# A change to a kernel

A Trainium2 kernel in raw Bass. Each change is traced through the code before it is run; then its result is given, and at the end why.

## The inputs

From the reference program:

~~~python
D_MODEL = 2048
BATCH = 1
SEQ = 256
DEPTH = 2
CHUNK = 64
Q_BLOCK = 128
N_A = DEPTH // 2
N_B = DEPTH - N_A
PLE_DIM = 256
RMS_EPS = 1e-6
NEG_INF = -1e30
SB_HEAD_DIM = 128
SB_HEADS = D_MODEL // SB_HEAD_DIM
SB_WIDTH = SB_HEADS * SB_HEAD_DIM
QK_NOPE_DIM = 128
QK_ROPE_DIM = 64
V_HEAD_DIM = 128
MLA_HEADS = D_MODEL // V_HEAD_DIM
Q_LORA_RANK = D_MODEL // 4
KV_LORA_RANK = D_MODEL // 4
MLA_WIDTH = MLA_HEADS * V_HEAD_DIM
QK_HEAD_DIM = QK_NOPE_DIM + QK_ROPE_DIM
ROPE_THETA = 10000.0
DEPTH_2 = 1
MIX_WIDTH = D_MODEL
ATTN_WIDTH = MIX_WIDTH // 2
CONV_WIDTH = MIX_WIDTH - ATTN_WIDTH
N_HEADS = 8
HEAD_DIM = ATTN_WIDTH // N_HEADS
QK_DIM = HEAD_DIM // 2
CONV_K = 3
D_FF = ((8 * D_MODEL + 3 * 256 - 1) // (3 * 256)) * 256
N_BUCKETS = 32
MAX_DISTANCE = 128
NORM_EPS = 1e-6
SUBLN_EPS = 1e-5
IN_COLS = 3 * ATTN_WIDTH + 3 * CONV_WIDTH
_drawn_inputs = setup_inputs
def setup_inputs(seed=0):
    out = dict(first_inputs(seed))
    for name, value in second_inputs(seed + 1).items():
        if name != "x":
            out[name + "_2"] = value
    return out
def setup_inputs(seed=0):
    import zlib
    import numpy as np
    out = dict(_drawn_inputs(seed))
    spreads = {}
    factors = {'lambda_q2_2': 8.0,
     'lambda_k2_2': 8.0,
     'subln_gain_2': 31.068,
     'conv_norm_gain_2': 22.538,
     'norm_ffn_post_2': 2.675,
     'lambda_q1_2': 64.0,
     'lambda_k1_2': 8.0}
    for name, (base, spread) in spreads.items():
        noise = np.random.default_rng([zlib.crc32(name.encode()), seed]).standard_normal(out[name].shape)
        drawn = base * np.exp(spread * noise) if base else spread * noise
        out[name] = __import__('jax').numpy.asarray(drawn.astype(out[name].dtype))
    for name, factor in factors.items():
        out[name] = (out[name] * factor).astype(out[name].dtype)
    return out
~~~

## The kernel

This version passes the check below. Parts that the changes do not touch are left out, as marked.

~~~python
import itertools
import math
from collections import deque
from contextlib import ExitStack
from dataclasses import dataclass, field
import numpy as np
import concourse.bass as bass
from concourse import mybir
F32 = mybir.dt.float32
F32R = mybir.dt.float32r
BF16 = mybir.dt.bfloat16
ALU = mybir.AluOpType
ACT = mybir.ActivationFunctionType
AX = mybir.AxisListType
P = 128
S = 256
D = 2048
KD = D // P
ROWS = [("pre0", 16), ("pre1", 16), ("mixpre", 16), ("post0", 16), ("post1", 16), ("kv", 16), ("mixpost", 16),
        ("ffnpre", 16), ("ffnpost", 16), ("ckv", 4), ("cq", 4), ("cw0", 8), ("cw1", 8), ("cw2", 8), ("cn", 8),
        ("sub", 1)]
GCOL = {n: sum(r for _, r in ROWS[:i]) for i, (n, r) in enumerate(ROWS)}
NROW2 = sum(r for _, r in ROWS) - P
NRAW = 3
NSPL = 4
AHEAD = 4
NEAR = 9
CH = 1024
CONST = ["ident", "tri", "ones", "perm", "mask", "cos", "sin", "negones"]
CW = {"cos": 256, "sin": 256}
NCST = sum(CW.get(n, P) for n in CONST)
OUTB = ((0, 4), (4, 4), (8, 4), (12, 2), (14, 2))
OUTB2 = ((0, 4), (4, 2), (6, 4), (10, 4), (14, 2))
RESB = ((0, 1), (1, 1)) + tuple((c, 2) for c in range(2, KD, 2))
YPARTS = ((0, 0, 1024), (0, 1024, 2048), (1, 0, 1024), (1, 1024, 1536), (1, 1536, 2048))
APART = (("mixpost", 7),)
XPARTS = ((0, 2), (2, 4), (4, 6), (6, 8), (8, 12), (12, 16))
QBLOCKS_B = ((0, slice(0, P)), (P, slice(P, 384)))
FIRST = (("x", 0), ("w", 0), ("x", 1), ("w", 1), ("w", 2), ("x", 2), ("x", 3))
QBLOCKS = ((0, P), (P, 384))
class Signals:
    def __init__(self):
        self.count, self.when, self.final = {}, {}, False
    def begin(self, final):
        self.count, self.final = {}, final
    def ev(self, sem, *names, by=1):
        n = self.count.get(sem, 0) + by
        self.count[sem] = n
        for name in names:
            self.when[name] = (sem, n)
        return sem, by
    def now(self, sem):
        return sem, self.count.get(sem, 0)
    def at(self, *name):
        return self.when[name] if self.final else None
class Waits:
    def __init__(self, e):
        self.e, self.seen = e, {}
    def wait_ge(self, *tokens):
        for token in tokens:
            if token is not None and self.seen.get(token[0], 0) < token[1]:
                self.seen[token[0]] = token[1]
                self.e.wait_ge(*token)
class Blank:
    def _none(self, *a, **kw):
        return self
# ... lines 67 to 102 left out
    def pairs(self):
        return (self.nt + 1) // 2
    def width(self, p):
        return min(2, self.nt - 2 * p)
class Plan:
    def __init__(self):
        self.steps, self.made = [], set()
        self.fg, self.bg = deque(), deque()
        self.groups, self.chunks = {}, []
        self.bank = {}
        self.ring = 0
        self.split = self.split_lo = 0
    def put(self, kind, *args, makes=()):
        self.steps.append((kind, *args))
        self.made.update(makes)
# ... lines 118 to 130 left out
    def drain(self, queue):
        while queue:
            self.turn(queue)
    def need(self, name):
        while name not in self.made:
            if not self.fg and not self.bg:
                raise ValueError(f"nothing makes {name}")
            self.turn(self.fg)
            if name not in self.made:
                self.turn(self.bg)
    def take(self, n):
        b = self.ring
        self.ring = (b + n) % 6
        return [(b + i) % 6 for i in range(n)]
    def splits(self, upto, lag=1):
        while self.split <= min(upto, self.total - 1):
            self.put("split_hi", self.split)
            self.split += 1
        while self.split_lo <= min(upto - lag, self.total - 1):
            self.put("split_lo", self.split_lo)
            self.split_lo += 1
    def begin(self, g, banks=None):
        nb = 2 if g.natural else (g.nt + 1) // 2 * (1 if g.one else 2)
        g.banks = banks or self.take(nb)
        g.bank_war = {b: self.bank.get(b) for b in g.banks}
        if g.name in self.groups:
            raise ValueError(f"two groups named {g.name}")
        self.groups[g.name] = g
    def feed(self, g):
        ci = g.fed
        ks = g.kts[ci:ci + (1 if ci < g.ones else g.per)]
        g.fed += len(ks)
        w = g.nt * P
        if g.view:
            parts = [p for j, k in enumerate(ks) for p in g.view(j, k)]
        else:
            parts = [(0, len(ks) * w, g.src[ks[0] * P:(ks[-1] + 1) * P, g.c0:g.c0 + w]
                      .rearrange("(c p) n -> p c n", p=P))]
        i = len(self.chunks)
        self.chunks.append((parts, len(ks) * w))
        g.chunks.append(i)
        if i < NEAR:
            self.splits(i + 1, 0)
        else:
            self.splits(i + min(AHEAD - 1, 2 + (i - NEAR) // 2))
        for k in ks:
            self.need((*g.x, k))
        self.put("chunk", i, g.name, ci, ks, 0)
        self.turn(self.bg)
        self.put("chunk", i, g.name, ci, ks, 1)
        self.turn(self.fg)
        self.turn(self.bg)
    def rest(self, g):
        while g.fed < len(g.kts):
            self.feed(g)
    def dense(self, g, banks=None):
        self.begin(g, banks)
        self.rest(g)
    def evict(self, g):
        kind = "nat" if g.natural else "tmp" if g.tmp else "evict"
        self.put(kind, g.name)
        for b in g.banks:
            self.bank[b] = ("free", g.name, 0 if g.natural else g.banks.index(b) // (1 if g.one else 2))
    def last_chunk(self):
        return ("used", len(self.chunks) - 1)
def build(nc, a, cst, onehot, gains, lams, out):
    ctx = ExitStack()
    with ctx:
        BASE = 16512
        pos = [BASE]
        def at_(name, shape, dt, off):
            return nc.alloc_sbuf_tensor_at(name, shape, dt, offset=off)
        def sb(name, shape, dt=F32):
            n = int(np.prod(shape[1:])) * (2 if dt == BF16 else 4)
            t = at_(name, shape, dt, pos[0])
            pos[0] += (n + 31) // 32 * 32
            return t
        xT = sb("xT", [P, KD, S])
        H = sb("H", [P, KD, 2 * S], F32R)
        R1 = pos[0]
        O = at_("O", [P, KD, 2 * S], F32R, R1)
        SL = [R1 + 32768 + 18432 * s for s in range(2)]
# ... lines 213 to 217 left out
        T = at_("T", [P, KD, S], F32, SL[0])
        PP = at_("PP", [P, KD, S], F32, SL[1])
        RAWL = {"ckv": at_("RAWL0", [P, 4, S], F32, SL[1]), "cq": at_("RAWL1", [P, 4, S], F32, SL[0])}
        GC = at_("GC", [P, 4, S], F32, SL[0] + 12288)
        CT = [at_(f"CT{m}", [P, 4, S], F32, SL[1 - m] + 12288 * (1 - m)) for m in range(2)]
        XNAT = at_("XNAT", [P, 2, D], F32, BASE + 16384)
        GROW = at_("GROW", [P, D], F32, BASE + 32768)
        ACTS = at_("ACTS", [P, 24, 2 * S], F32R, R1)
        T2 = at_("T2", [P, 2, D], F32, R1 + 49152)
        SG = at_("SG", [P, 4, S], F32, R1 + 65536)
        XN = at_("XN", [P, 2, D], F32, SL[0])
        GN = at_("GN", [P, 2, P], F32, SL[1])
        OH = at_("OH", [32, 384], F32, SL[1] + 1024)
        RB = at_("RB", [32, 8], F32, SL[1] + 2560)
        MR = at_("MR", [1, 384], F32, SL[1] + 2592)
        BV = at_("BV", [8, 384], F32, SL[1] + 4128)
        LM = at_("LM", [1, 4, 64], F32, SL[1] + 5664)
        LP = at_("LP", [1, 2, 64], F32, SL[1] + 6688)
        LS = at_("LS", [1, 8], F32, SL[1] + 7200)
        NG = at_("NG", [P, 2, P], F32, SL[1] + 7232)
        pos[0] = R1 + 69632
        L1 = pos[0]
        CKV = sb("CKV", [P, 4, 2 * S], F32R)
        CQ = sb("CQ", [P, 4, 2 * S], F32R)
        RT = at_("RT", [P, 8, S], F32, L1)
        KRAW = at_("KRAW", [P, KD, 64], F32, L1 + 12288)
        KR = sb("KR", [P, S])
        PN = sb("PN", [P, 2, S])
        RAW = sb("RAW", [P, NRAW, CH])
        WH = sb("WH", [P, NSPL, CH], F32R)
        WL = sb("WL", [P, NSPL, CH], F32R)
        CS = sb("CS", [P, NCST])
# ... lines 250 to 255 left out
        GAIN = sb("GAIN", [P, 256])
        NLAM = sb("NLAM", [P, 3])
        EPS = sb("EPS", [P, 1])
        TMP = [sb(f"TMP{i}", [P, 2, S]) for i in range(2)]
        SQ = sb("SQ", [P, 2, S])
        ACC = sb("ACC", [P, 2, S])
        RSX = sb("RSX", [P, S])
        RS = sb("RS", [P, S])
        RC = sb("RC", [P, 2])
# ... lines 265 to 268 left out
        SUMS = sb("SUMS", [P, 2, P], F32R)
        RV, RW = SQ[:, 0, :], SQ[:, 1, :]
        SM = sb("SM", [P, 16])
        TMPG = [sb(f"TMPG{i}", [P, 2, S]) for i in range(2)]
        if pos[0] > 229344:
            raise ValueError(f"SBUF over by {pos[0] - 229344}")
        ps = ctx.enter_context(nc.psum_tensor("ps", [P, 8, 512], F32))
        bvd = nc.dram_tensor("bvd", (8, 384), F32, kind="Internal").ap()
        def sem(name):
            return ctx.enter_context(nc.semaphore(name))
        dense_done, turned, summed_sq, attended = sem("dense_done"), sem("turned"), sem("summed_sq"), sem("attended")
        hi_ready, copied, x_high, squared, act_att = (sem(n) for n in ("hi_ready", "copied", "x_high", "squared",
                                                                      "act_att"))
# ... lines 282 to 289 left out
        ev, at, now = sig.ev, sig.at, sig.now
        def gain(name, c, n=1):
            return GAIN[:, GCOL[name] + c:GCOL[name] + c + n]
        def bc(ap, n=2):
            return ap.unsqueeze(1).broadcast_to([P, n, ap.shape[-1]])
        def backwards(ap):
            dims = [list(d) for d in ap.ap]
            step, n = dims[-1]
            return bass.AP(ap.tensor, ap.offset + step * (n - 1), dims[:-1] + [[-step, n]])
        def twice(ap):
            return ap.rearrange("p (a b c) -> p a b c", a=8, b=2)
        def shared(i):
            k0 = 8 * groups["kr"].chunks.index(i)
            return KRAW[:, k0:k0 + 8, :].unsqueeze(2).broadcast_to([P, 8, 2, 64])
        def halves(ap):
            return ap.rearrange("p (b n) -> p b n", b=2)
        def goal(g, p):
            if g.tmp:
                return TMPG[g.tmp0 + p][:, :, :]
            dst = g.dst[:, 2 * p:2 * p + g.width(p), :]
            return backwards(dst) if g.back else dst
        def blocks_of(norm):
            return OUTB2 if norm == "mixpost" else OUTB
        def apart_block(norm):
            i = LASTSQ[norm]
            return next(f"out2_{n_}" for n_, (t0, _) in enumerate(blocks_of(norm)) if t0 == 2 * i)
        def tiles(t, c):
            return t[:, c:c + 2, :]
        LASTSQ = {"pre0": 7, "post0": 7, "kv": 7, "ckv": 1, "cq": 1, "post1": 7, "mixpre": 7, "conv": 3,
                  "mixpost": 7, "ffnpre": 7}
        NDIM = {"ckv": 512, "cq": 512, "conv": 1024}
        def xbank(c):
            return 7 if c == 1 else 4 + c // 2 % 2
        def ordered(total):
            pl = Plan()
            pl.total = total
            K16 = list(range(KD))
            def task(*units):
                return deque(u if isinstance(u, tuple) else (None, u) for u in units)
            def do(kind, *args, makes=(), frees=(), bank=()):
                def unit():
                    pl.put(kind, *args, *[pl.bank.get(b) for b in bank], makes=makes)
                    for b, name in frees:
                        pl.bank[b] = name
                return unit
            def both(*units):
                def unit():
                    for u in units:
                        u()
                return unit
            def xfetch(c):
                b = xbank(c)
                return do("xfetch", c, bank=sorted({b, xbank(c + 1)}),
                          frees=[(xbank(c + j), ("xcopy", c + j)) for j in range(2)])
            def xgain(c, n=2):
                return do("xgain", c, n, makes=[("h0", c + j) for j in range(n)])
            def square(norm, i):
                return do("square", norm, i, makes=[("sq", norm, i)])
            def addsq(norm, i):
                return do("addsq", norm, i)
            def rstd(norm, cols=False, b=6):
                units = [do("ones", norm, b, bank=[b], frees=[(b, ("rs", norm))]), do("rstd", norm, b,
                                                                                      makes=[("rs", norm)])]
                return units
            def rcols(norm):
                return do("rcols", norm, bank=[7], frees=[(7, ("rc", norm))], makes=[("rc", norm)])
# ... lines 356 to 378 left out
            def att_a(p):
                h0 = 2 * p
                pause = [None] if p == 7 else [None, None]
                return task(
                    do("a_scores", p, bank=[6, 7]), do("a_exp", p), None, do("a_soft", p), do("a_split", p), None, None,
                    do("a_cum", p), *pause,
                    do("a_pv", p, makes=[("pv", "A", p)]),
                    (("g", "A", p // 2), do("gated", "A", p, frees=[(6, ("ogate", "A", p)), (7, ("ogate", "A", p))])),
                    do("gated_low", "A", p, makes=[("o0", h0), ("o0", h0 + 1)]))
            w = a["w_in_a"][0]
            h = ("h0",)
            def head(name, c0, dst, war, **kw):
                g = Group(name, w, c0, 4, K16, H, h, dst=dst, war=war, **kw)
                pl.dense(g)
                if g.natural:
                    pl.need(("rc", "pre0"))
                pl.evict(g)
# ... lines 396 to 416 left out
            def outproj(name, src, kts, xs, x, dst, norm):
                gs = [Group(f"{name}{n_}", src, P * t0, nt, kts, xs, x, per=8 // nt, dst=dst[:, t0:t0 + nt, :],
                            lead=n_ == 1, solo=(norm, t0 // 2) in APART) for n_, (t0, nt) in enumerate(blocks_of(norm))]
                for n_, (t0, nt) in enumerate(blocks_of(norm)):
# ... lines 421 to 439 left out
                    for i in range(t0 // 2, (t0 + nt) // 2):
# ... lines 441 to 443 left out
                        if (norm, i) not in APART:
                            pl.put("tgain", norm, i)
            def residual(norm, war, made):
                units = []
                for n_, (c, n) in enumerate(RESB):
                    u = [do("res", norm, c, n, war)]
                    if n_:
                        c0, n0 = RESB[n_ - 1]
                        u.append(do("res_low", norm, c0, n0, makes=[(*made, c0 + q) for q in range(n0)]))
                    units.append(both(*u))
                units.append(do("res_low", norm, KD - 2, 2, makes=[(*made, KD - 2), (*made, KD - 1)]))
                return units
# ... lines 456 to 460 left out
                def pp(m, banks=None):
                    g = Group(f"pp{l}_{m}", wpp, 512 * m, 4, [0, 1], CQ, ("ptile", l), dst=PP[:, 4 * m:4 * m + 4, :],
                              war=(("pv", "AB"[l], 7),), one=True)
                    pl.dense(g, banks)
                    return g
# ... lines 466 to 481 left out
                def gated(m):
                    if m:
                        pl.evict(gates[m])
                    pl.put("sigm", l, m)
                    made = [[(nextnorm, 4 * m + 2 * n_ + q) for q in range(2)] for n_ in range(2)]
                    war = pl.o_read if l else pl.h_read
                    pl.fg.append(task(do("gupd", l, m), do("next", l, m, 0, war, makes=made[0]),
                                      do("next", l, m, 1, war, makes=[*made[1], ("next", l, m, 1)])))
# ... lines 490 to 506 left out
            wait_next = (("next", 0, 3, 1), None)
            pl.bg.append(task(wait_next, None, both(*rstd("kv")), None, None, None, rcols("kv")))
            pl.fg.append(task(*[do("hb", c, pl.xs_read, makes=[("hb", c), ("hb", c + 1)]) for c in range(0, KD, 2)]))
            def latent(name, src, xs, x, war):
# ... lines 511 to 536 left out
            def att_b(p):
                h0 = 2 * p
                j = p // 2
                return task(
                    (("rope", j), do("b_scores", p, bank=[6, 7])), do("b_soft", p), None, do("b_prob", p), None,
                    do("b_turn", p), None, do("b_pv", p, makes=[("pv", "B", p)]),
                    (("g", "B", j), do("gated", "B", p, pl.hkv_read,
                                       frees=[(6, ("ogate", "B", p)), (7, ("ogate", "B", p))])),
                    do("gated_low", "B", p, makes=[("o1", h0), ("o1", h0 + 1)]))
# ... lines 546 to 551 left out
                def groupb(name, src, xs, x, dst, kts=K4, **kw):
                    g = Group(f"{name}b{j}", src, kw.pop("c0", 512 * j), kw.pop("nt", 4), kts, xs, x, dst=dst, **kw)
                    pl.dense(g)
                    pl.evict(g)
                def group_g():
                    groupb("g", a["w_in_b"][0], O, ("hb",), gT[s], kts=K16, c0=512 + 512 * j, norm="kv", silu=True,
                           war=war)
                    pl.made.add(("g", "B", j))
# ... lines 560 to 565 left out
                def vq(jj, k, j=j):
                    return [(jj * 512, 512, w_uq[k * P:(k + 1) * P, 4 * j:4 * j + 4, 0:128])]
                def vr(jj, k, j=j):
                    return [(jj * 256, 256, w_uq[k * P:(k + 1) * P, 4 * j:4 * j + 4, 128:192])]
# ... lines 570 to 584 left out
            def att_c(hd):
                return task(
                    do("c_scores", hd, bank=[6, 7]), do("c_bias", hd), do("c_soft", hd), None, do("c_prob", hd), None, None, None,
                    do("c_turn", hd), None,
                    do("c_pv", hd, makes=[("pv", "C", hd)], frees=[(6, ("ccopy", hd))]),
                    None, do("c_ones", hd), do("c_rstd", hd, frees=[(7, ("cvar", hd))]),
                    do("c_norm", hd, pl.xs_read), do("c_low", hd, makes=[("o2", hd)]))
            def block2(name, c0, **kw):
                g = Group(name, w, c0, 4, K16, H, h, norm="mixpre", **kw)
                pl.dense(g)
                pl.need(("rs", "mixpre"))
                return g
# ... lines 597 to 607 left out
                g = block2(f"hc{m}", 5120 + 512 * m, tmp=True,
                           war=(("conv", 0),) if m else (("gupd", 1, 3),))
                if m:
                    pl.need(("conv", 0, 1))
                pl.evict(g)
                pl.put("cmul", m)
                if m:
                    pl.need(("o2", 3))
                pl.fg.append(task(do("cfir", m, 0, 0), do("cfir", m, 0, 1), both(do("cfir", m, 0, 2), do("cfir", m, 1, 0)),
                                  do("cfir", m, 1, 1), do("cfir", m, 1, 2, makes=[("cfir", m, 1)])))
                g = block2(f"hb{m}", 3072 + 512 * m, tmp=True, war=(("cmul", m),))
                pl.need(("cfir", m, 1))
                pl.evict(g)
                if m == 0:
                    pl.fg.append(task(do("conv", m, 0), do("conv", m, 1, makes=[("conv", 0, 1)])))
            pl.h2_read = pl.last_chunk()
            pl.fg.append(task(do("conv", 1, 0), do("conv", 1, 1, makes=[("conv", 1, 1)]), both(*rstd("conv", b=7)),
                              *[both(*([do("cnorm", c, pl.xs_read)] if c < 8 else []),
                                     *([do("cnorm_low", c - 2, makes=[("o2", 6 + c), ("o2", 7 + c)])] if c else []))
                                for c in range(0, 10, 2)]))
            outproj("out2_", a["w_out_2"][0], K16, O, ("o2",), T, "mixpost")
            pl.drain(pl.bg)
            both(*rstd("mixpost"))()
            pl.put("tgain", "mixpost", 7)
            units = residual("mixpost", pl.h2_read, ("h3",))
            both(*units[0:3])()
            pl.fg.append(task(*units[3:]))
            wg, wu, wdn = a["w_gate_2"][0], a["w_up_2"][0], a["w_down_2"][0]
            acts_war = pl.last_chunk()
            def up(f, f0):
                tiles_ = ("a24",) if f0 else ("a", 0)
                ups = [do("up", f, n_, f - f0, acts_war) for n_ in range(2)]
                low = [do("up_low", f, n_, f - f0, makes=[(*tiles_, 4 * f + 2 * n_ + q) for q in range(2)]
                          + ([("up", f, 1)] if n_ else [])) for n_ in range(2)]
                pl.fg.append(task(ups[0], both(ups[1], low[0]), low[1]))
            g0 = Group("fg0", wg, 0, 4, K16, H, ("h3",), dst=SG, slow=True, late=True)
            u0 = [Group(f"fu0{'ab'[n_]}", wu, 2 * P * n_, 2, K16, H, ("h3",), per=4, tmp=True, tmp0=n_, late=True,
                        war=(("conv", 1),)) for n_ in range(2)]
            pl.begin(g0)
            pl.begin(u0[0])
            pl.bg.append(task((("h3", KD - 1), None),
                              *[both(square("ffnpre", i), *([addsq("ffnpre", i)] if i else [])) for i in range(8)], None, both(*rstd("ffnpre"))))
            for n_ in range(4):
                pl.feed(g0)
                pl.feed(g0)
                if n_ == 3:
                    pl.evict(g0)
                pl.feed(u0[0])
            pl.evict(u0[0])
            pl.dense(u0[1])
            pl.evict(u0[1])
            pl.need(("rs", "ffnpre"))
            pl.put("late_scale", "fg0", "ffnpre", True)
            for g in u0:
                pl.put("late_scale", g.name, "ffnpre", False)
            up(0, 0)
            prev = ("up", 0)
            for part, (f0, f1) in enumerate(((0, 6), (6, 11))):
                for f in range(max(f0, 1), f1):
                    g = Group(f"fg{f}", wg, 512 * f, 4, K16, H, ("h3",), dst=SG, norm="ffnpre", silu=True,
                              war=(("up", f - 1),), lead=f in (1, 6))
                    pl.dense(g)
                    pl.need(("up", f - 1, 1))
                    pl.evict(g)
                    g = Group(f"fu{f}", wu, 512 * f, 4, K16, H, ("h3",), tmp=True, norm="ffnpre",
                              war=(("up", f - 1),))
                    pl.dense(g)
                    pl.evict(g)
                    up(f, f0)
                if part == 0:
                    for m in range(4):
                        g = Group(f"dn0_{m}", wdn, 512 * m, 4, list(range(24)), ACTS, ("a", 0), natural=True,
                                  dst=T2[:, :, 512 * m:512 * m + 512])
                        pl.dense(g, [6, 7] if m == 3 else None)
                        if m < 3:
                            pl.evict(g)
                    acts_war = pl.last_chunk()
            pl.h3_read = pl.groups["fu10"].chunks[-1]
            for m in range(4):
                g = Group(f"dn1_{m}", wdn, 512 * m, 4, list(range(24, 44)), ACTS, ("a24",), natural=True, k0=24,
                          halves=m == 3, onto=m == 3)
                pl.begin(g, [6, 7] if m == 3 else None)
                if m == 0:
                    b0 = (pl.ring + 2) % 6
                    units = [None] * 3
                    for q in range(4):
                        units += [None, do("rows", q, b0, bank=[b0, b0 + 1]), None,
                                  do("rows_out", q, b0, frees=[(b, ("rowed", q)) for b in (b0, b0 + 1)])]
                    pl.bg.append(task(*units))
                pl.rest(g)
                pl.put("down", m)
                for b in g.banks:
# ... lines 700 to 707 left out
        INRSX = ("pre0", "kv", "mixpre", "ffnpre")
        loads = [i for i, (parts, _) in enumerate(chunks) if parts]
        place = {i: n for n, i in enumerate(loads)}
        XHIGH = {"post0": O, "post1": O, "mixpost": H}
        def normed(norm):
            return RSX if norm in INRSX else RS
# ... lines 714 to 725 left out
                return tiles(RAWL[norm], 2 * i), ("ready", norm, i)
# ... lines 727 to 729 left out
        def slot_of(kind, p):
            return (p // 2) % 2, 2 * (p % 2)
        def rope_tiles(which):
            return [KR[:, :]] if which == "kr" else [qR[which % 2][:, i, :] for i in range(2)]
        def tensor_engine(e):
            pe = Waits(e)
            def mm(o, l, r, start=False):
                return e.matmul(o, l, r, start=start, stop=True, skip_group_check=True)
            def idle(n, when):
                l, r = (TMPG[1][:, 0, 0:P], TMPG[1][:, 1, 0:P]) if when == "first" else (C["ones"], C["cos"][:, 0:P])
                for _ in range(n):
                    mm(ps[:, 6 if when == "first" else 7, S:384], l, r, True)
            def tr(o, i):
                idn = C["ident"] if i.shape[0] == P else C["ident"][0:i.shape[0], 0:i.shape[0]]
                return e.transpose(o, i, idn)
# ... lines 745 to 802 left out
            def pv(kind, slot, vi, nb, p):
                for j in range(nb):
                    vc = (vi + j) * P
                    mm(ps[:, 6 + j, P:S], Vn[slot][:, 1, vc:vc + P], F1[:, j, S:384], True)
                    m = mm(ps[:, 6 + j, 0:S], Vn[slot][:, 0, vc:vc + P], F1[:, j, 0:S])
                m.then_inc(*ev(attended, ("pv", kind, p)))
            def turn(j):
                tr(ps[:, 6 + j, 0:P], F2[:, j, 0:P])
                tr(ps[:, 6 + j, P:S], F2[:, j, P:S])
                return tr(ps[:, 6 + j, S:384], F2[:, j, S:384])
            for kind, *args in steps:
# ... lines 814 to 838 left out
                elif kind == "ones":
# ... lines 840 to 842 left out
                    if not apart:
                        pe.wait_ge(at(*war) if war else None, at("in", "cst"), at("acc", norm, i))
                        pe.wait_ge(at("folded", norm))
                        mm(ps[:, b, 0:S], C["ones"], ACC[:, 0, :], True).then_inc(*ev(summed_sq, ("ones", norm)))
                    else:
                        pe.wait_ge(at("sqhalf", norm))
# ... lines 849 to 852 left out
                elif kind == "rcols":
                    norm, war = args
                    pe.wait_ge(at(*war) if war else None, at("rs", norm))
                    rs = normed(norm)
                    tr(ps[:, 7, 0:P], rs[:, 0:P])
                    tr(ps[:, 7, P:S], rs[:, P:S]).then_inc(*ev(turned, ("trc", norm)))
                elif kind == "gain1":
                    pe.wait_ge(at(*args[0]), at("in", "gain1"))
# ... lines 861 to 865 left out
                elif kind == "lam_all":
                    pe.wait_ge(at(*args[0]), at("lamv",))
                    mm(ps[:, 7, 0:3], C["ones"][0:1, :], LS[:, 4:7], True).then_inc(*ev(turned, ("tlam",)))
                elif kind == "ptiles":
                    l, war = args[0], args[-1]
# ... lines 871 to 875 left out
                elif kind == "a_scores":
                    p, w6, w7 = args
                    s, i0 = slot_of("A", p)
                    pe.wait_ge(at(*w6), at(*w7), at("ready", f"q{p // 2}", p % 2), at("ready", f"k{p // 2}", p % 2))
                    for j in range(2):
                        q, k = qT[s][:, i0 + j, :], kT[s][:, i0 + j, :]
# ... lines 882 to 896 left out
                elif kind == "a_pv":
                    p, = args
                    s, i0 = slot_of("A", p)
                    pe.wait_ge(at("weights", "A", p), at("ready", f"v{p // 2}", 0))
                    pv("A", s, i0, 2, p)
                elif kind == "b_scores":
                    p, w6, w7 = args
                    s, i0 = slot_of("B", p)
                    jg = p // 2
                    pe.wait_ge(at(*w6), at(*w7), at("ready", f"kb{jg}", p % 2), at("ready", f"qb{jg}", p % 2),
                               at("roped", "kr"), at("roped", jg))
                    for b in (6, 7):
# ... lines 909 to 925 left out
                elif kind == "b_pv":
                    p, = args
                    s, i0 = slot_of("B", p)
                    pe.wait_ge(at("weights", "B", p), at("ready", f"vb{p // 2}", 0))
                    pv("B", s, i0, 2, p)
                elif kind == "c_scores":
                    hd, w6, w7 = args
                    s, i = hd // 4, hd % 4
                    pe.wait_ge(at(*w6), at(*w7), at("ready", f"qc{s}", i // 2), at("ready", f"kc{s}", i // 2))
                    for q0, o in QBLOCKS_B:
                        for j in range(2):
# ... lines 937 to 944 left out
                elif kind == "c_pv":
                    hd, = args
                    pe.wait_ge(at("weights", "C", hd), at("ready", f"vc{hd // 4}", 0))
                    pv("C", hd // 4, hd % 4, 1, hd)
                elif kind == "c_ones":
                    hd, = args
                    pe.wait_ge(at("csq", hd))
                    mm(ps[:, 7, 0:S], C["ones"], F2[:, 0, 0:S], True).then_inc(*ev(attended, ("cones", hd)))
                elif kind == "rope_perm":
                    which, war = args
                    pe.wait_ge(at(*war), at("krs",) if which == "kr" else at("ready", f"rb{which}", 0))
                    for n_, x in enumerate(rope_tiles(which)):
                        m = mm(ps[:, 7, n_ * S:(n_ + 1) * S], C["perm"], x, n_ == 0)
                    m.then_inc(*ev(turned, ("perm", which)))
                elif kind == "rows":
                    m_, b0, *wars = args
                    pe.wait_ge(*[at(*war) for war in wars], at("xres", "mixpost", KD - 2))
                    for t in range(2):
                        for j in range(4):
                            m = tr(ps[:, b0 + t, j * P:(j + 1) * P], xT[:, 4 * m_ + j, t * P:(t + 1) * P])
                    m.then_inc(*ev(turned, ("trow", m_)))
        def scalar_engine(e):
            ac = Waits(e)
            table = [0]
            def act(o, i, f, **kw):
                need = 1 if f in (ACT.Exp, ACT.Ln) else 2 if f in (ACT.Silu, ACT.Sigmoid) else table[0]
                if need == 1 and table[0] != 1:
                    e.preload_act_table_set("natural_log_exp_and_others")
                table[0] = need
                return e.activation(o, i, f, **kw)
            def exp_table():
                if table[0] != 1:
                    e.preload_act_table_set("natural_log_exp_and_others")
                    table[0] = 1
            sq_free, acc_free = [None], [None]
            def softmax_exp(b0, n, scale, p, kind):
                for j in range(n):
                    for q, (c0, c1) in enumerate(QBLOCKS):
                        cc = 2 * q + j
                        m = e.activation(F2[:, j, c0:c1], ps[:, b0 + j, c0:c1], ACT.Exp, bias=SM[:, 4 + cc:5 + cc],
                                         scale=scale, accum_out=SM[:, 8 + cc:9 + cc])
                m.then_inc(*ev(act_att, ("exps", kind, p)))
            for kind, *args in steps:
# ... lines 988 to 994 left out
                elif kind in ("evict", "tmp"):
# ... lines 996 to 998 left out
                    for p in range(g.pairs):
# ... lines 1000 to 1002 left out
                        for name in g.war:
                            ac.wait_ge(at(*name, g.tmp0 + p) if g.tmp else at(*name))
                        if g.one:
                            act(dst, ps[:, b, :].rearrange("p (a b) -> p a b", a=2), ACT.Copy).then_inc(
# ... lines 1007 to 1093 left out
                elif kind == "gated":
                    which, p = args[0], args[1]
                    OB = {"A": O, "B": H}[which]
# ... lines 1097 to 1228 left out
        def scalar_loads(e):
            e.dma_start(GN[:, 0, :], gains[0:P, :]).then_inc(*ev(landed["gain0"], ("in", "gain0"), by=16))
        def vector_engine(e):
            dv = Waits(e)
            def tt(o, x, y, op):
                return e.tensor_tensor(o, x, y, op)
            def stt(o, x, s, y, op0, op1):
                return e.scalar_tensor_tensor(out=o, in0=x, scalar=s, in1=y, op0=op0, op1=op1)
            def ts(o, x, s1, op0, s2=None, op1=None):
                if op1 is None:
                    return e.tensor_scalar(o, x, s1, None, op0)
                return e.tensor_scalar(o, x, s1, s2, op0, op1)
            def newton(o, v, w, done):
                stt(w, o, -0.5, o, ALU.mult, ALU.mult).then_inc(*ev(small))
                dv.wait_ge(now(small))
                tt(w, w, v, ALU.mult).then_inc(*ev(small))
                dv.wait_ge(now(small))
                stt(o, w, 1.5, o, ALU.add, ALU.mult).then_inc(*ev(small, done))
            def low_of(dst, c, name, n, *events):
                for j in range(n):
                    m = stt(dst[:, c + j, S:2 * S], xT[:, c + j, :], gain(name, c + j),
                            dst[:, c + j, 0:S].bitcast(F32), ALU.mult, ALU.subtract)
                m.then_inc(*ev(x_low, *events))
            def sum_squares(norm, i):
                tt(ACC[:, :, :], ACC[:, :, :], SQ[:, :, :], ALU.add).then_inc(*ev(added, ("acc", norm, i)))
                if i == LASTSQ[norm] and (norm, i) not in APART:
                    dv.wait_ge(now(added))
                    tt(ACC[:, 0, :], ACC[:, 0, :], ACC[:, 1, :], ALU.add).then_inc(*ev(added, ("folded", norm)))
            def softmax_max(b0, n, scale, p, kind):
                dv.wait_ge(now(dve_att))
                e.tensor_reduce(SM[:, 0:n], ps[:, b0:b0 + n, 0:P], AX.X, ALU.max)
                e.tensor_reduce(SM[:, 2:2 + n], ps[:, b0:b0 + n, P:384], AX.X, ALU.max).then_inc(*ev(dve_att))
                dv.wait_ge(now(dve_att))
                ts(SM[:, 4:8], SM[:, 0:4], -scale, ALU.mult).then_inc(*ev(dve_att, ("negmax", kind, p)))
            def softmax_sum(p, kind):
                dv.wait_ge(at("exps", kind, p))
                e.reciprocal(SM[:, 12:16], SM[:, 8:12]).then_inc(*ev(dve_att))
                dv.wait_ge(now(dve_att))
            e.memset(TMPG[1][:, :, :], 0.0).then_inc(*ev(small, ("zeros",)))
            e.memset(EPS[:, :], 1e-6).then_inc(*ev(small, ("eps",)))
            for kind, *args in steps:
# ... lines 1270 to 1279 left out
                elif kind in ("evict", "tmp"):
# ... lines 1281 to 1284 left out
                    for p in range(g.pairs):
# ... lines 1286 to 1291 left out
                        dv.wait_ge(at("half", g.name, p))
                        tt(dst, ps[:, b:b + n, 0:S], dst, ALU.add).then_inc(*ev(evicted, *names))
                    if g.norm:
                        dv.wait_ge(at("rs", g.norm))
                        for p, dst in enumerate(dsts):
                            dv.wait_ge(at("sum", g.name, p))
# ... lines 1298 to 1301 left out
                elif kind == "late_scale":
                    g, norm, silu = groups[args[0]], args[1], args[2]
                    dv.wait_ge(at("rs", norm))
                    for p in range(g.pairs):
                        dst = TMPG[g.tmp0 + p][:, :, :] if g.tmp else g.dst[:, 2 * p:2 * p + 2, :]
# ... lines 1307 to 1325 left out
                elif kind == "rstd":
                    norm, b = args
                    rs = normed(norm)
                    dv.wait_ge(at("ln", norm))
                    ts(RV, ps[:, b, 0:S], 1.0 / NDIM.get(norm, D), ALU.mult, 1e-6, ALU.add).then_inc(
                        *ev(small, ("var", norm)))
                    dv.wait_ge(at("rs0", norm), at("var", norm))
# ... lines 1333 to 1352 left out
                elif kind == "lam_dot":
                    dv.wait_ge(at("in", "lm"))
                    tt(LP[:, :, :], LM[:, 0:4:2, :], LM[:, 1:4:2, :], ALU.mult).then_inc(*ev(small))
                    dv.wait_ge(now(small))
                    e.tensor_reduce(LS[:, 0:2], LP[:, :, :], AX.X, ALU.add).then_inc(*ev(small, ("lamdot",)))
                    dv.wait_ge(at("lamexp",))
                    tt(LS[:, 4:5], LS[:, 3:4], LS[:, 2:3], ALU.subtract).then_inc(*ev(small))
                    dv.wait_ge(now(small))
                    ts(LS[:, 4:5], LS[:, 4:5], -(0.8 - 0.6 * math.exp(0.0)), ALU.add).then_inc(*ev(small))
                    dv.wait_ge(now(small))
                    stt(LS[:, 7:8], LS[:, 4:5], -1.0, LS[:, 4:5], ALU.mult, ALU.max).then_inc(*ev(small))
# ... lines 1364 to 1381 left out
                elif kind == "a_soft":
                    p, = args
                    dv.wait_ge(at("softplus", p), at("cum", p - 1) if p else None)
                    stt(F2[:, :, :], ps[:, 6:8, 0:384], 0.0, F1[:, :, :], ALU.max, ALU.add).then_inc(*ev(dve_att))
                    dv.wait_ge(now(dve_att))
                    tt(F2[:, :, 0:P], F2[:, :, 0:P], bc(C["mask"]), ALU.mult)
# ... lines 1388 to 1394 left out
                elif kind == "gated":
# ... lines 1396 to 1399 left out
                    name = "o0" if which == "A" else "o1"
                    dv.wait_ge(at("pv", which, p), at("ready", gname, p % 2),
                               at(name, 2 * p - 4) if p >= 2 else now(x_low))
                    tt(tm[:, :, :], ps[:, 6:8, 0:S], gT[s][:, i0:i0 + 2, :], ALU.mult).then_inc(
                        *ev(dve_att, ("ogate", which, p)))
                elif kind == "gated_low":
                    which, p = args
                    OB = {"A": O, "B": H}[which]
# ... lines 1408 to 1424 left out
                elif kind == "c_bias":
                    hd, = args
                    dv.wait_ge(at("scores", "C", hd), at("in", "rt"))
                    tt(ps[:, 6:8, 0:P], ps[:, 6:8, 0:P], bc(RT[:, hd, P:S]), ALU.add)
                    tt(ps[:, 6:8, P:384], ps[:, 6:8, P:384], bc(RT[:, hd, :]), ALU.add).then_inc(*ev(dve_att))
                elif kind == "c_soft":
                    hd, = args
# ... lines 1432 to 1447 left out
                elif kind == "c_rstd":
                    hd = args[0]
                    vv = F1[:, 0, 0:S]
                    dv.wait_ge(at("cones", hd))
                    ts(vv, ps[:, 7, 0:S], 1.0 / P, ALU.mult, NLAM[:, 2:3], ALU.add).then_inc(
                        *ev(dve_att, ("cvar", hd)))
                    dv.wait_ge(now(dve_att))
# ... lines 1455 to 1468 left out
                elif kind == "res":
                    norm, c, n, _ = args
                    tm = TMP[c // 2 % 2][:, c % 2:c % 2 + n, :]
                    dv.wait_ge(at("rs", norm), at("tgain", norm, c // 2),
                               at("xres", norm, c - 4 if c > 4 else 1) if c >= 4 else now(x_low))
                    tt(tm, T[:, c:c + n, :], bc(RS[:, :], n), ALU.mult).then_inc(*ev(x_low))
                    dv.wait_ge(now(x_low))
                    tt(xT[:, c:c + n, :], xT[:, c:c + n, :], tm, ALU.add).then_inc(*ev(x_low, ("xres", norm, c)))
                elif kind == "res_low":
                    norm, c, n = args
# ... lines 1479 to 1486 left out
                elif kind == "gupd":
                    l, m_ = args
                    for n_ in range(2):
                        c = 4 * m_ + 2 * n_
                        dv.wait_ge(at("sigm", l, m_, n_), at("ready", f"pp{l}_{m_}", n_))
                        tt(tiles(T, c), tiles(T, c), tiles(PP, c), ALU.mult).then_inc(*ev(added))
                    dv.wait_ge(now(added))
                    for n_ in range(2):
                        c = 4 * m_ + 2 * n_
                        tt(tiles(xT, c), tiles(xT, c), tiles(T, c), ALU.add).then_inc(
                            *ev(added, ("xnew", l, c), ("gupd", l, m_, n_)))
                elif kind == "next":
# ... lines 1499 to 1511 left out
                elif kind == "lat_norm":
                    name, c = args
                    tm = TMP[c // 2]
                    dv.wait_ge(at("rs", name), now(x_low))
                    for j in range(2):
                        m = stt(tm[:, j, :], RAWL[name][:, c + j, :], gain(name, c + j), RS[:, :], ALU.mult, ALU.mult)
# ... lines 1518 to 1525 left out
                elif kind == "kr_scale":
                    dv.wait_ge(at("rs", "kv"), at("sum", "kr", 0))
                    tt(KR[:, :], KR[:, :], RSX[:, :], ALU.mult).then_inc(*ev(evicted, ("krs",)))
                elif kind == "rope":
# ... lines 1530 to 1543 left out
                elif kind == "cmul":
                    m_, = args
                    for n_ in range(2):
                        gtile = tiles(GC, 2 * n_)
                        dv.wait_ge(at("ready", f"hc{m_}", n_), at("ready", f"gc{m_}", n_))
                        tt(gtile, gtile, TMPG[n_][:, :, :], ALU.mult).then_inc(*ev(added, ("cmul", m_, n_)))
                elif kind == "cfir":
# ... lines 1551 to 1553 left out
                        dv.wait_ge(at("cmul", m_, n_), at("pv", "C", 3) if m_ else None)
                        for u, y, ch in uy:
                            m = ts(y, u, gain("cw2", ch), ALU.mult)
                    else:
                        dv.wait_ge(at("tap", m_, n_, tap - 1))
                        for u, y, ch in uy:
                            m = stt(y[:, tap:S], u[:, 0:S - tap], gain(f"cw{2 - tap}", ch), y[:, tap:S],
                                    ALU.mult, ALU.add)
                    m.then_inc(*ev(added, ("tap", m_, n_, tap)))
                elif kind == "conv":
                    m_, n_ = args
                    i = 2 * m_ + n_
                    c2 = tiles(CT[m_], 2 * n_)
                    dv.wait_ge(at("ready", f"hb{m_}", n_), at("tap", m_, n_, 2))
                    tt(c2, c2, TMPG[n_][:, :, :], ALU.mult).then_inc(*ev(added, ("cmix", m_, n_), ("conv", m_, n_)))
                    if i:
                        dv.wait_ge(at("sq", "conv", i), at("acc", "conv", i - 1))
                        sum_squares("conv", i)
                elif kind == "cnorm":
                    c, war = args
                    tm = TMP[c // 2 % 2]
                    dv.wait_ge(at("rs", "conv"), now(x_low))
                    for j in range(2):
                        m = stt(tm[:, j, :], CT[c // 4][:, c % 4 + j, :], gain("cn", c + j), RS[:, :],
                                ALU.mult, ALU.mult)
                    m.then_inc(*ev(x_low, ("cn", c)))
                elif kind == "cnorm_low":
                    c, = args
                    tm = TMP[c // 2 % 2]
                    dv.wait_ge(at("xhi", "cn", c), at("cn", c))
                    tt(O[:, 8 + c:10 + c, S:2 * S], tm[:, :, :], O[:, 8 + c:10 + c, 0:S].bitcast(F32),
                       ALU.subtract).then_inc(*ev(x_low, ("o2", 8 + c), ("o2", 9 + c)))
                elif kind == "up":
                    f, n_, fk, war = args
                    k = 4 * fk + 2 * n_
                    tm = TMPG[n_]
                    dv.wait_ge(at("ready", f"fu{f}", n_) if f else at("ready", f"fu0{'ab'[n_]}", 0),
                               at("ready", f"fg{f}", n_))
                    tt(tm[:, :, :], tm[:, :, :], tiles(SG, 2 * n_), ALU.mult).then_inc(*ev(added, ("upmul", f, n_)))
                elif kind == "up_low":
                    f, n_, fk = args
                    k = 4 * fk + 2 * n_
                    tm = TMPG[n_]
                    dv.wait_ge(at("xhi", "up", f, n_), at("upmul", f, n_))
                    base = 0 if f < 6 else 24
                    tt(ACTS[:, k:k + 2, S:2 * S], tm[:, :, :], ACTS[:, k:k + 2, 0:S].bitcast(F32),
                       ALU.subtract).then_inc(*ev(x_low, ("up", f, n_), *([("up", f)] if n_ else []),
                                                  *[("a24" if base else "a", *(() if base else (0,)), base + k + q)
                                                    for q in range(2)]))
                elif kind == "down":
                    m_, = args
                    g = groups[f"dn1_{m_}"]
                    cols = slice(512 * m_, 512 * m_ + 512)
                    dv.wait_ge(at("in", "grow"))
                    if g.onto:
                        dv.wait_ge(at("dsq", m_, 0))
                        tt(T2[:, 0, cols], ps[:, g.banks[0], :], GROW[:, cols], ALU.mult).then_inc(
                            *ev(added, ("dgain", m_, 0)))
                        continue
                    dv.wait_ge(at("full", g.name, 0), at("ready", f"dn0_{m_}", 0))
                    for t in range(2):
                        tt(T2[:, t, cols], ps[:, g.banks[t], :], T2[:, t, cols], ALU.add).then_inc(
                            *ev(evicted, ("dsum", m_, t), *([("free", g.name, 0)] if t else [])))
                    for t in range(2):
                        dv.wait_ge(at("dsq", m_, t), at("dsum", m_, t))
                        tt(T2[:, t, cols], T2[:, t, cols], GROW[:, cols], ALU.mult).then_inc(
                            *ev(added, ("dgain", m_, t)))
                elif kind == "last_norm":
                    dv.wait_ge(at("dsq", 3, 1))
                    e.tensor_reduce(SM[:, 8:10], SM[:, 0:8].rearrange("p (t m) -> p t m", t=2), AX.X, ALU.add).then_inc(
                        *ev(small, ("rowsum",)))
                    dv.wait_ge(now(small))
                    ts(SM[:, 10:12], SM[:, 8:10], 1.0 / D, ALU.mult, 1e-6, ALU.add).then_inc(*ev(small))
                    tt(T2[:, 1, 1536:D], ps[:, 7, :], GROW[:, 1536:D], ALU.mult).then_inc(*ev(added, ("dgain", 3, 1)))
                    dv.wait_ge(at("rs0", "ffnpost"), now(small))
                    newton(RC[:, :], SM[:, 10:12], SM[:, 14:16], ("rs", "ffnpost"))
                elif kind == "finish":
                    dv.wait_ge(at("rs", "ffnpost"), at("rowed", 3), at("dgain", 3, 1))
                    for n_, (t_, c0, c1) in enumerate(YPARTS):
                        d = T2[:, t_, c0:c1]
                        stt(d, d, RC[:, t_:t_ + 1], XNAT[:, t_, c0:c1], ALU.mult, ALU.add).then_inc(
                            *ev(added, ("y", n_)))
        def sync_engine(e):
            sp = Waits(e)
            xr = a["x"].rearrange("a (t p) d -> p (a t) d", p=P)
            def load_chunk(i):
                slot = place[i] % NRAW
                if place[i] >= NRAW:
                    sp.wait_ge(at("lo", loads[place[i] - NRAW]))
                for off, n, src in chunks[i][0]:
                    dst = RAW[:, slot, off:off + n]
                    if len(src.shape) == 3:
                        dst = dst.rearrange("p (a b) -> p a b", a=src.shape[1])
                    e.dma_start(dst, src).then_inc(*ev(raw_in[slot], ("raw", i), by=16))
            e.dma_start(CS[:, 0:P], cst[:, 0:P]).then_inc(*ev(landed["ident"], ("in", "ident"), by=16))
            def load_x(m):
                c0, c1 = XPARTS[m]
                e.dma_start(XN[:, :, P * c0:P * c1], xr[:, :, P * c0:P * c1]).then_inc(
                    *ev(landed[f"x{m}"], ("in", f"x{m}"), by=16))
# ... lines 1653 to 1706 left out
        def _(e):
            tensor_engine(e)
        @block.vector
        def _(e):
            vector_engine(e)
        @block.scalar
        def _(e):
            scalar_loads(e)
            scalar_engine(e)
        @block.gpsimd
        def _(e):
            gpsimd_engine(e)
        @block.sync
        def _(e):
            sync_engine(e)
_INS = ["x", "p", "w_in_a", "w_out_a", "w_in_b", "w_uq", "w_out_b", "w_dkv", "w_uk", "w_uv", "w_ple_proj",
# ... lines 1723 to 1752 left out
def kernel(**inputs):
# ... lines 1754 to 1757 left out
    for name in _INS:
        v = np.ascontiguousarray(inputs[name])
        arrays[f"in_{name}"] = v
        aps[name] = nc.dram_tensor(f"in_{name}", v.shape, mybir.dt.from_np(v.dtype), kind="ExternalInput").ap()
    cst, oh = constants()
    arrays["cst"], arrays["oh"] = cst, oh
    c_ap = nc.dram_tensor("cst", cst.shape, F32, kind="ExternalInput").ap()
    o_ap = nc.dram_tensor("oh", oh.shape, F32, kind="ExternalInput").ap()
# ... lines 1766 to 1771 left out
    g_ap = nc.dram_tensor("gains", arrays["gains"].shape, F32, kind="ExternalInput").ap()
    l_ap = nc.dram_tensor("lams", arrays["lams"].shape, F32, kind="ExternalInput").ap()
    y = nc.dram_tensor("out", (1, S, D), F32, kind="ExternalOutput").ap()
# ... lines 1775 to 1778 left out
~~~

## The check

Each version is built for the chip and then run in the instruction-level simulator with its race detector on. The run must end, and the outputs must be finite and agree with the reference within bounds. A version can fail by a data race, a semaphore race, a deadlock, NaN or inf, wrong values, a read of memory that it has not written, or a refusal by the build. The simulator fills memory that was never written with NaN and refuses most reads of bytes that still belong to an earlier tile. The race detector takes semaphore waits and drains, with what follows from them, as order. Queue order serves between TensorE's matmuls and transposes, except in the row-tile case below; on another engine it does not order a compute instruction's write after an earlier compute instruction's read, whatever the distance. It also counts as data races, when nothing orders them, two engines on one PSUM bank and 32-partition quadrant, reads included; two matmuls from different row tiles of one tiling mode into one bank and quadrant; and two Pool instructions in which different Q7 cores both read or both write the same 16 partitions, the cores being counted from each operand's start partition. A wait on an engine's compute instruction covers its earlier compute instructions. Most reads of SBUF or PSUM bytes last written under another tensor's name are refused, padding included.

## Change 1, to the kernel above

~~~diff
--- before.py
+++ after.py
@@ -641,26 +641,20 @@
                           + ([("up", f, 1)] if n_ else [])) for n_ in range(2)]
                 pl.fg.append(task(ups[0], both(ups[1], low[0]), low[1]))
             g0 = Group("fg0", wg, 0, 4, K16, H, ("h3",), dst=SG, slow=True, late=True)
-            u0 = [Group(f"fu0{'ab'[n_]}", wu, 2 * P * n_, 2, K16, H, ("h3",), per=4, tmp=True, tmp0=n_, late=True,
-                        war=(("conv", 1),)) for n_ in range(2)]
+            u0 = Group("fu0", wu, 0, 4, K16, H, ("h3",), slow=True, tmp=True, late=True, war=(("conv", 1),))
             pl.begin(g0)
-            pl.begin(u0[0])
-            pl.bg.append(task((("h3", KD - 1), None),
-                              *[both(square("ffnpre", i), *([addsq("ffnpre", i)] if i else [])) for i in range(8)], None, both(*rstd("ffnpre"))))
-            for n_ in range(4):
+            pl.begin(u0, [*pl.take(2), 6, 7])
+            squares = [both(square("ffnpre", i), *([addsq("ffnpre", i)] if i else [])) for i in range(8)]
+            scaled = [do("late_scale", "fg0", "ffnpre", True), do("late_scale", "fu0", "ffnpre", False)]
+            pl.bg.append(task((("h3", KD - 1), None), *[u for q in squares for u in (q, None)], (("fu0",), None), *rstd("ffnpre"),
+                              *scaled, lambda: up(0, 0)))
+            for n_ in range(8):
                 pl.feed(g0)
-                pl.feed(g0)
-                if n_ == 3:
+                if n_ == 7:
                     pl.evict(g0)
-                pl.feed(u0[0])
-            pl.evict(u0[0])
-            pl.dense(u0[1])
-            pl.evict(u0[1])
-            pl.need(("rs", "ffnpre"))
-            pl.put("late_scale", "fg0", "ffnpre", True)
-            for g in u0:
-                pl.put("late_scale", g.name, "ffnpre", False)
-            up(0, 0)
+                pl.feed(u0)
+            pl.evict(u0)
+            pl.made.add(("fu0",))
             prev = ("up", 0)
             for part, (f0, f1) in enumerate(((0, 6), (6, 11))):
                 for f in range(max(f0, 1), f1):
@@ -1587,8 +1581,7 @@
                     f, n_, fk, war = args
                     k = 4 * fk + 2 * n_
                     tm = TMPG[n_]
-                    dv.wait_ge(at("ready", f"fu{f}", n_) if f else at("ready", f"fu0{'ab'[n_]}", 0),
-                               at("ready", f"fg{f}", n_))
+                    dv.wait_ge(at("ready", f"fu{f}", n_), at("ready", f"fg{f}", n_))
                     tt(tm[:, :, :], tm[:, :, :], tiles(SG, 2 * n_), ALU.mult).then_inc(*ev(added, ("upmul", f, n_)))
                 elif kind == "up_low":
                     f, n_, fk = args
~~~

### Trace

1. The hunks in order.
   - `u0`: two groups `fu0a`/`fu0b` (nt 2, per 4, `tmp0` 0 and 1) become one `fu0` (nt 4, `slow`, `tmp`, `late`, war `("conv",1)`). It touches `TMPG[0..1]`, the weight chunks and the chunk order.
   - `pl.begin(u0, [*pl.take(2), 6, 7])`: pair 1 moves to PSUM banks 6 and 7.
   - The background task: each square is followed by an empty turn. A gate on `("fu0",)` follows, then `ones` and `rstd` as separate units, two `late_scale` units and `lambda: up(0, 0)`.
   - The loop: 8 trips, `g0` and `u0` fed once each, `g0` evicted in trip 7.
   - The removed tail: `need(("rs","ffnpre"))`, direct `late_scale` puts and a direct `up(0, 0)`.
   - DVE `up`: for f=0 it waits on `("ready","fu0",n_)`.

2. Chunk counts. For nt=4, `w` is 512 and a chunk of `CH` 1024 elements holds two k. The old loop fed `g0` 2×4=8 times for 16 k, so `slow` still gives two k per feed. `u0` now has the same shape and flags: feed 0 has k 0,1, feed 4 has k 8,9 and feed 7 has k 14,15. Eight feeds finish both groups. Before, `fu0a` and `fu0b` took 4+4 chunks of 4×256=1024 elements, so the chunk total and RAW slot size stay equal. `load_chunk` paces slots by chunk index, not by group.

3. Bank numbers. Let the ring be r, which is even because every visible take is 2 or 4. `g0` takes r..r+3 mod 6 and `take(2)` takes r+4, r+5. Can an operand such as `ps[:, b:b+n, 0:S]` meet non-adjacent banks? With r=4, `g0` has [4,5,0,1] and `u0` has [2,3,6,7]; each pair is adjacent, and the passing code must already index by pair for a wrapped list. The six ring banks are used once each, so `g0` and `u0` do not overlap.

4. Who held banks 6 and 7 before? `both(*rstd("mixpost"))()` runs before the begin, with b=6, so `pl.bank[6]` is `("rs","mixpost")`. Bank 7's last visible claim is `rstd("conv", b=7)`, giving `("rs","conv")`. `begin` copies both into `bank_war`. DVE `rstd` reads `ps[:, b, 0:S]` for the variance and waits on `("rs0", norm)` before finishing, so the rs event follows both readers. The steps that raise these events were put earlier and none of them needs `fu0`, so the wait closes without a cycle.

5. Does background work use bank 6 while `fu0` accumulates? The only PSUM users queued are `ones` and `rstd` for ffnpre. They sit behind `(("fu0",), None)`, and `pl.made.add(("fu0",))` comes after `pl.evict(u0)`. `evict` sets `bank[6]` and `bank[7]` to `("free","fu0",1)`, since index 2//2 = 3//2 = 1. `do` reads `pl.bank.get(b)` when the unit runs, so PE `ones` waits on the drain of pair 1. The DVE add into `dst` follows `at("half", g.name, p)`, so the ACT half-copy precedes it as well. This separates the two readers of bank 6 from the new matmul by semaphores, which the bank rule of the Trainium skill's PSUM page requires, engine pairs and reads included.

6. `idle` writes `ps[:, 7, S:384]` with start true, which would destroy part of a live tile. Is it called under `lead` at `fg1`, while `fu0` pair 1 is draining? `lead=f in (1, 6)` gives the same flag to `fg6`. At that point `dn0_3` sits live in [6, 7], because `if m < 3: pl.evict(g)` skips it and `dn1_3` is `onto` it. An idle matmul into bank 7 under `lead` would have broken the passing version, so `lead` is not that. Whether `slow` reaches `idle` lies in the omitted `chunk` lines and stays open; no printed line makes that call.

7. Queue progress. `residual` yields 9+1=10 units; three ran, so 7 remain in `fg`. Each feed turns `fg` once and `need` turns it further, so h3 15 is made at the latest before chunk k 14,15 of `g0`. The background task then has 16 square turns, the gate, two rstd units, two scales and the lambda. Leftover squares run during `fg1`'s feeds, which turn `bg` twice each. Can `need(("up",0,1))` find both queues empty? It turns `fg`, then `bg`; the lambda pushes the up task to `fg`, whose last unit makes `("up",0,1)`. It terminates.

8. The lambda runs late: which `acts_war` does it see? `up` reads the enclosing variable when called. The reassignment comes after part 0's `dn0` groups, while `pl.need(("up", f - 1, 1))` at f=1 forces the call earlier. The value is the last `out2_` chunk, as before. That protects O, which ACTS k 0..3 (R1..R1+8191) overlays.

9. The removed `need(("rs","ffnpre"))`: does DVE reach `fg1`'s scale before the rstd step? `evict(fg1)` is put only after `need(("up",0,1))`, and the task order is ones, rstd, late_scale, late_scale, up. So every DVE rs step precedes it in the stream. PE has `ones` before the end of the plan for `fg1`. PE chunks of `fg1` reuse banks r..r+3 and need `("free","fg0",p)`. A late group carries no `norm` in its eviction, so rs is not needed for that and no cycle forms. `fu1` takes r+4, r+5, r, r+1; the last two wait for `fg1` pair 0, drained after up 0, whose `ones` is already issued.

10. Buffers. `TMPG[g.tmp0 + p]`: other tmp groups pass no `tmp0` and write both tiles, so its default is 0. The war waits are `("conv",1,0)` and `("conv",1,1)`, both emitted by the `conv` step. `fu1` waits `("up",0,p)`, emitted by `up_low`; `fg1` waits `("up",0)`, emitted with n_=1, before rewriting SG. `late_scale` addresses both pairs with its range over `g.pairs`. The event it leaves is in omitted lines, but `fg0` is awaited as `("ready","fg0",n_)` for n_ 0 and 1, so the two-pair form exists.

11. Splitting `ones` and `rstd` puts chunk steps between them. Bank 6 is marked `("rs","ffnpre")` at `ones` and no group names bank 6 until `dn0_3`, which waits on that mark. RSX, SQ and ACC have no other visible user there: `RV, RW` are SQ, the squares have all been put, and `rstd` alone reuses it. For bank 7, `dn0_3` now waits on `("free","fu0",1)`, an event that exists.

12. The ring ends 2 lower than before (6 taken instead of 8). Does `b0 = (pl.ring + 2) % 6` depend on the absolute value? It is relative, even, so b0+1 ≤ 5, and `rows` takes its wars from `pl.bank` when it runs. The shift keeps adjacency and ordering.

13. Weighing: no printed line gives a fault. The riskiest new access is `fu0` pair 1 in banks 6 and 7. It is closed before by `bank_war` from `("rs","mixpost")` and `("rs","conv")`, and after by the gate on `("fu0",)` with `("free","fu0",1)`. The residual doubt is what `slow` does in the omitted chunk code and whether `idle` touches bank 7 in that window; it would show as wrong values or as a bank conflict. The forecast is a pass.

Verdict before the run: it passes the check (chance of passing: 77 in 100).

### Result

The version passed the check. It also gave the right result on a Trainium2 chip.

## Why change 1 passed

A near version failed with a data race:

~~~text
PsumBankConflict: PSUM bank conflict (core 0): Activation READ(ps) and the earlier PE WRITE(ps) both use PSUM bank 6, partitions 0-31, and nothing orders them: the earlier instruction is PE instruction #8166 and engine Activation is only synchronized with PE instructions through #8162.
Prior Instruction I-9154 :  PE Matmult out=[dt.float32@ps_set+3328:[[4096, 128], [1, 256]]] in=[dt.float32r@H_50_set+7680:[[8192, 128], [1, 256]], dt.float32r@WL_92_set+2816:[[4096, 128], [1, 128]]] start_tensor_calc=False stop_tensor_calc=True tile_size=(128, 128) tile_position=(0, 0) 
[cut]
~~~

From that version to this one:

~~~diff
--- before.py
+++ after.py
@@ -647,5 +647,5 @@
             squares = [both(square("ffnpre", i), *([addsq("ffnpre", i)] if i else [])) for i in range(8)]
             scaled = [do("late_scale", "fg0", "ffnpre", True), do("late_scale", "fu0", "ffnpre", False)]
-            pl.bg.append(task((("h3", KD - 1), None), *[u for q in squares for u in (q, None)], *rstd("ffnpre"),
+            pl.bg.append(task((("h3", KD - 1), None), *[u for q in squares for u in (q, None)], (("fu0",), None), *rstd("ffnpre"),
                               *scaled, lambda: up(0, 0)))
             for n_ in range(8):
@@ -655,4 +655,5 @@
                 pl.feed(u0)
             pl.evict(u0)
+            pl.made.add(("fu0",))
             prev = ("up", 0)
             for part, (f0, f1) in enumerate(((0, 6), (6, 11))):
~~~

The risk is bank 6, which has two users here. `pl.begin(u0, [*pl.take(2), 6, 7])` accumulates pair 1 of `fu0` there, and `rstd("ffnpre")` puts its ones-matmul there, which engines other than TensorE then read. `do` takes `pl.bank.get(b)` when the unit runs, and `begin` leaves `pl.bank[6]` as it is: up to this point only `evict` and a unit's `frees` write it. Before `pl.evict(u0)` it still names `("rs","mixpost")`, so the wait would not cover `fu0`. The gate `(("fu0",), None)` with `pl.made.add(("fu0",))` after the evict makes the unit run later and pick up `("free","fu0",1)`.

The near version lacks exactly those two pieces. Its message names a PE write at `ps_set+3328`, which is 6×512+256, bank 6. The moving operand `H_50_set+7680` is 15×512, so k=15, in the last chunk of `fu0`. Activation was synchronised with PE only through #8162, while the write is #8166. The Activation read is likely the logarithm read of the ones result; the message does not name it. The deciding rule is in the check and the Trainium skill's PSUM page: two engines on one bank and quadrant need a semaphore order, reads included. That `ones` takes its wait when it is put comes from the code.

The trace in hindsight. The forecast was right, and step 5 decided it: the gate, the `evict` entry and the late lookup are the real reasons. One claim fails. Step 7, "Leftover squares run during `fg1`'s feeds": the near run has a bank 6 conflict against the k=15 matmul, so its `ones` was likely put in the last `fu0` feed, after all 16 square turns. With one unit per turn, 7 feeds finish the residual and 9 feeds give 18 background turns, which fits; `turn` is left out. Step 6 rested on unseen `chunk` code and an inference about `lead`; the pass settles that doubt and the one about `slow` for this version. The recounted banks, ring shift and residual units in steps 2, 7, 9 and 12 agree with the code.

To carry over. When a group moves into a PSUM bank that a queued helper also uses, and the helper reads its wait from a table as it is put, check that it cannot be put before the group's eviction updates that table.
